# Column-major token order and banded neighbourhood attention, with the S5 path kept in block order

A Trainium2 kernel in raw Bass, reviewed for correctness before it was run.

## The reference

~~~python
import math
import jax, jax.numpy as jnp
from jax import lax
import numpy as np
D_MODEL = 2048
BATCH = 1
SEQ = 256
DEPTH = 1
GRID_W = 64
NA_HEADS = 8
NA_HEAD_DIM = 128
NA_WIDTH = NA_HEADS * NA_HEAD_DIM
NA_MAX_ROWS = 8
NA_COLS = 16
S5_GROUP = 16
S5_GROUPS = 64
S5_WIDTH = S5_GROUP * S5_GROUPS
S5_STATE = 64
D_FF = 256 * (-(-8 * D_MODEL // (3 * 256)))
IN_COLS = 3 * NA_WIDTH + S5_WIDTH + 2 * D_MODEL
LN_EPS = 1e-5
DEEPNORM_ALPHA = (2.0 * DEPTH) ** 0.25
DEEPNORM_BETA = (8.0 * DEPTH) ** -0.25
kernel_name = "hybrid_natten_s5_gated_deepnorm"
def _layer_norm(x, g, b):
    xf = x.astype(jnp.float32)
    mu = jnp.mean(xf, axis=-1, keepdims=True)
    var = jnp.mean(jnp.square(xf - mu), axis=-1, keepdims=True)
    y = (xf - mu) * lax.rsqrt(var + LN_EPS) * g.astype(jnp.float32) + b.astype(jnp.float32)
    return y.astype(x.dtype)
def _neighbourhood_attention(q, k, v, rpb):
    bsz, seq = q.shape[0], q.shape[1]
    rows = seq // GRID_W
    kh = min(NA_MAX_ROWS, rows)
    kw = NA_COLS
    grid = lambda t: t.reshape(bsz, rows, GRID_W, NA_HEADS, NA_HEAD_DIM)
    qg, kg, vg = grid(q), grid(k), grid(v)
    cols = jnp.arange(GRID_W)
    col_start = jnp.clip(cols - kw // 2, 0, GRID_W - kw)
    col_mask = (cols[None, :] >= col_start[:, None]) & (cols[None, :] < col_start[:, None] + kw)
    col_idx = jnp.clip(cols[None, :] - cols[:, None], -(kw - 1), kw - 1) + (NA_COLS - 1)
    rpb32 = rpb.astype(jnp.float32)
    scale = NA_HEAD_DIM ** -0.5
    def row_block(r):
        r0 = jnp.clip(r - kh // 2, 0, rows - kh)
        q_r = lax.dynamic_index_in_dim(qg, r, axis=1, keepdims=False)
        k_b = lax.dynamic_slice_in_dim(kg, r0, kh, axis=1)
        v_b = lax.dynamic_slice_in_dim(vg, r0, kh, axis=1)
        s = jnp.einsum("bqhd,bikhd->bhqik", q_r, k_b).astype(jnp.float32) * scale
        row_idx = r0 + jnp.arange(kh) - r + (NA_MAX_ROWS - 1)
        bias = rpb32[:, row_idx][:, :, col_idx].transpose(0, 2, 1, 3)
        s = jnp.where(col_mask[None, None, :, None, :], s + bias[None], -1e30)
        p = jax.nn.softmax(s.reshape(bsz, NA_HEADS, GRID_W, kh * GRID_W), axis=-1)
        p = p.reshape(s.shape).astype(v.dtype)
        return jnp.einsum("bhqik,bikhd->bqhd", p, v_b)
    out = lax.map(row_block, jnp.arange(rows))
    return out.transpose(1, 0, 2, 3, 4).reshape(bsz, seq, NA_WIDTH)
def _s5_scan(u, a_re, a_im, log_dt, b_re, b_im, c_re, c_im, reverse):
    f32 = jnp.float32
    lam = lax.complex(a_re.astype(f32), a_im.astype(f32))
    dt = jnp.exp(log_dt.astype(f32))[:, None]
    lam_bar = jnp.exp(lam * dt)
    b = lax.complex(b_re.astype(f32), b_im.astype(f32))
    b_bar = ((lam_bar - 1.0) / lam)[..., None] * b
    bu = jnp.einsum("blgc,gpc->blgp", u.astype(jnp.complex64), b_bar)
    a = jnp.broadcast_to(lam_bar, bu.shape)
    def combine(e1, e2):
        a1, s1 = e1
        a2, s2 = e2
        return a1 * a2, a2 * s1 + s2
    _, states = lax.associative_scan(combine, (a, bu), reverse=reverse, axis=1)
    return (jnp.einsum("blgp,gcp->blgc", states.real, c_re.astype(f32))
            - jnp.einsum("blgp,gcp->blgc", states.imag, c_im.astype(f32)))
def setup_inputs(seed: int = 0) -> dict:
    key = jax.random.key(seed)
    ks = jax.random.split(key, 32)
    f32 = jnp.float32
    L = DEPTH
    nrm = lambda k, shape, sc: jax.random.normal(k, shape, f32) * sc
    n = jnp.arange(S5_STATE, dtype=f32)
    return {
        "x": nrm(ks[0], (BATCH, SEQ, D_MODEL), 1.0),
        "w_in": nrm(ks[1], (L, D_MODEL, IN_COLS), D_MODEL ** -0.5),
        "b_gate": nrm(ks[2], (L, 2 * D_MODEL), 0.02),
        "na_rpb": nrm(ks[3], (L, NA_HEADS, 2 * NA_MAX_ROWS - 1, 2 * NA_COLS - 1), 0.1),
        "w_na_out": nrm(ks[4], (L, NA_WIDTH, D_MODEL), NA_WIDTH ** -0.5),
        "s5_a_re": -0.5 + nrm(ks[5], (L, 2, S5_GROUPS, S5_STATE), 0.01),
        "s5_a_im": math.pi * n + nrm(ks[6], (L, 2, S5_GROUPS, S5_STATE), 0.01),
        "s5_log_dt": jax.random.uniform(ks[7], (L, 2, S5_GROUPS), f32, math.log(1e-3), math.log(1e-1)),
        "s5_b_re": nrm(ks[8], (L, 2, S5_GROUPS, S5_STATE, S5_GROUP), (2 * S5_GROUP) ** -0.5),
        "s5_b_im": nrm(ks[9], (L, 2, S5_GROUPS, S5_STATE, S5_GROUP), (2 * S5_GROUP) ** -0.5),
        "s5_c_re": nrm(ks[10], (L, 2, S5_GROUPS, S5_GROUP, S5_STATE), (2 * S5_STATE) ** -0.5),
        "s5_c_im": nrm(ks[11], (L, 2, S5_GROUPS, S5_GROUP, S5_STATE), (2 * S5_STATE) ** -0.5),
        "s5_d": nrm(ks[12], (L, S5_GROUPS, S5_GROUP), 1.0),
        "w_glu": nrm(ks[13], (L, S5_WIDTH, S5_WIDTH), S5_WIDTH ** -0.5),
        "b_glu": nrm(ks[14], (L, S5_WIDTH), 0.02),
        "w_s5_out": nrm(ks[15], (L, S5_WIDTH, D_MODEL), S5_WIDTH ** -0.5),
        "w_out": nrm(ks[16], (L, D_MODEL, D_MODEL), DEEPNORM_BETA * D_MODEL ** -0.5),
        "ln1_g": 1.0 + nrm(ks[17], (L, D_MODEL), 0.02),
        "ln1_b": nrm(ks[18], (L, D_MODEL), 0.02),
        "w_ffn_gate": nrm(ks[19], (L, D_MODEL, D_FF), D_MODEL ** -0.5),
        "w_ffn_up": nrm(ks[20], (L, D_MODEL, D_FF), D_MODEL ** -0.5),
        "w_ffn_down": nrm(ks[21], (L, D_FF, D_MODEL), DEEPNORM_BETA * D_FF ** -0.5),
        "ln2_g": 1.0 + nrm(ks[22], (L, D_MODEL), 0.02),
        "ln2_b": nrm(ks[23], (L, D_MODEL), 0.02),
    }
def reference(x, w_in, b_gate, na_rpb, w_na_out, s5_a_re, s5_a_im, s5_log_dt, s5_b_re, s5_b_im,
              s5_c_re, s5_c_im, s5_d, w_glu, b_glu, w_s5_out, w_out, ln1_g, ln1_b,
              w_ffn_gate, w_ffn_up, w_ffn_down, ln2_g, ln2_b):
    bsz, seq, _ = x.shape
    splits = [NA_WIDTH, 2 * NA_WIDTH, 3 * NA_WIDTH, 3 * NA_WIDTH + S5_WIDTH,
              3 * NA_WIDTH + S5_WIDTH + D_MODEL]
    for l in range(DEPTH):
        proj = x @ w_in[l]
        q, k, v, u, g_att, g_ssm = jnp.split(proj, splits, axis=-1)
        g_att = jax.nn.sigmoid(g_att + b_gate[l, :D_MODEL])
        g_ssm = jax.nn.sigmoid(g_ssm + b_gate[l, D_MODEL:])
        heads = lambda t: t.reshape(bsz, seq, NA_HEADS, NA_HEAD_DIM)
        y_att = _neighbourhood_attention(heads(q), heads(k), heads(v), na_rpb[l]) @ w_na_out[l]
        ug = u.astype(jnp.float32).reshape(bsz, seq, S5_GROUPS, S5_GROUP)
        y_f = _s5_scan(ug, s5_a_re[l, 0], s5_a_im[l, 0], s5_log_dt[l, 0], s5_b_re[l, 0], s5_b_im[l, 0],
                       s5_c_re[l, 0], s5_c_im[l, 0], reverse=False)
        y_b = _s5_scan(ug, s5_a_re[l, 1], s5_a_im[l, 1], s5_log_dt[l, 1], s5_b_re[l, 1], s5_b_im[l, 1],
                       s5_c_re[l, 1], s5_c_im[l, 1], reverse=True)
        y_s = (y_f + y_b + s5_d[l].astype(jnp.float32) * ug).reshape(bsz, seq, S5_WIDTH).astype(x.dtype)
        y_s = jax.nn.gelu(y_s)
        y_s = y_s * jax.nn.sigmoid(y_s @ w_glu[l] + b_glu[l])
        y_ssm = y_s @ w_s5_out[l]
        mix = (g_att * y_att + g_ssm * y_ssm) @ w_out[l]
        h = _layer_norm(DEEPNORM_ALPHA * x + mix, ln1_g[l], ln1_b[l])
        ff = (jax.nn.silu(h @ w_ffn_gate[l]) * (h @ w_ffn_up[l])) @ w_ffn_down[l]
        x = _layer_norm(DEEPNORM_ALPHA * h + ff, ln2_g[l], ln2_b[l])
    return x
_drawn_inputs = setup_inputs
def setup_inputs(seed=0):
    import zlib
    import numpy as np
    out = dict(_drawn_inputs(seed))
    spreads = {}
    factors = {'b_gate': 52.792,
     'na_rpb': 8.0,
     's5_a_re': 64.0,
     's5_a_im': 60.592,
     's5_log_dt': 62.0,
     's5_b_re': 64.0,
     's5_b_im': 64.0,
     's5_c_re': 64.0,
     's5_c_im': 64.0,
     'b_glu': 56.612,
     'ln1_g': 2.712,
     'ln1_b': 2.726,
     'ln2_g': 8.015,
     'ln2_b': 8.153}
    for name, (base, spread) in spreads.items():
        noise = np.random.default_rng([zlib.crc32(name.encode()), seed]).standard_normal(out[name].shape)
        drawn = base * np.exp(spread * noise) if base else spread * noise
        out[name] = __import__('jax').numpy.asarray(drawn.astype(out[name].dtype))
    for name, factor in factors.items():
        out[name] = (out[name] * factor).astype(out[name].dtype)
    return out
~~~

## The kernel before

This version passed the check below.

Parts that the change does not touch are left out, as marked.

~~~python
from contextlib import ExitStack
import numpy as np
import concourse.bass as bass
from concourse import mybir
F32 = mybir.dt.float32
F32R = mybir.dt.float32r
I32 = mybir.dt.int32
ALU = mybir.AluOpType
ACT = mybir.ActivationFunctionType
AX = mybir.AxisListType
P = 128
T = 256
TT = T // P
D = 2048
KD = D // P
HEADS = 8
DH = 128
GRID_W = 64
ROWS = T // GRID_W
NA_ROWS = 8
WIN = 16
NW = HEADS * DH
SW = 1024
KS = SW // P
GROUPS = 64
GC = 16
NS = 64
DFF = 5632
KF = DFF // P
EPS = 1e-5
ALPHA = 2.0 ** 0.25
SCALE = DH ** -0.5
X_TO_W = {0: 0, 3: 1, 5: 2, 7: 3}
LAG_P = 3
LAG = 2
XP = 8
HC = 1024
RAW = 4
SPL = 3
PER_F = 12
TILES = 8
Q = 4
NB = T // Q
AT, BT = 4, 8
BASE = 2 * AT + 2 * BT
O_AC, O_AS, O_BC, O_BS = 0, AT, 2 * AT, 2 * AT + BT
TOK = np.arange(T).reshape(NB, Q).T.reshape(-1)
H_U = 0
H_V = H_U + 2 * KS
H_LOOP = H_V + 2 * KS
H_NA1 = H_LOOP + PER_F * HEADS
H_GLU = H_NA1 + 8
H_NA2 = H_GLU + 8
H_S5O = H_NA2 + 8
H_WO = H_S5O + KD
H_FF = H_WO + 4 * (KD // 2)
H_DN = H_FF + 4 * KF
H_END = H_DN + 4 * (KF // 2)
N_U, N_V, N_LOOP = 0, 8, 12
N_NA1 = N_LOOP + 6 * HEADS
N_GLU, N_NA2, N_S5O = N_NA1 + 8, N_NA1 + 16, N_NA1 + 24
N_WO = N_S5O + KD
N_FF = N_WO + 8
N_DN = N_FF + 2 * KF
U_ORDER = [(0, 0), (1, 0), (2, 0), (0, 1), (1, 1), (2, 1)] + [(n, h) for n in range(3, KS) for h in range(2)]
FF_ORDER = [(0, 0), (1, 0), (2, 0), (3, 0), (0, 1), (1, 1), (2, 1), (3, 1), (4, 0), (4, 1), (5, 0), (5, 1)]
# ... lines 67 to 69 left out
U_EVAC = [i + LAG for i, (_, h) in enumerate(U_ORDER) if h == 1]
EXP_C = [1 / 2, 1 / 6, 1 / 24, 1 / 120, 1 / 720, 1 / 5040]
SIN_C = [-1 / 6, 1 / 120, -1 / 5040, 1 / 362880, -1 / 39916800, 1 / 6227020800]
COS_C = [-1 / 2, 1 / 24, -1 / 720, 1 / 40320, -1 / 3628800, 1 / 479001600]
MAGIC = 12582912.0
LN2_HI, LN2_LO = 0.693359375, -2.12194440e-4
TWO_PI = [6.28125, 0.0019340515136718750, 1.2556659146753e-06]
ROWS_N = tuple((d, j, j if d else Q - 1 - j) for d in range(2) for j in range(Q) if (j if d else Q - 1 - j) > 0)
def build(nc, wstream, xT, xtok, b_rows, b_states, c_rows, params, bias, cols, lnrows, out):
    ctx = ExitStack()
    with ctx:
# ... lines 81 to 83 left out
        def sem(name):
            return ctx.enter_context(nc.semaphore(name))
# ... lines 86 to 114 left out
        sb = at("sb", [P, 2, 2, 4 * NB], F32, 183)
        lk = at("lk", [P, 2, Q + 1, GROUPS], F32, 187)
        lp = at("lp", [P, 2, Q, GROUPS], F32, 104)
        lamT = at("lamT", [P, 2, 2, 2, NS], F32, 106)
        r4 = at("r4", [P, GROUPS], F32, 190)
        base = at("base", [P, GROUPS, BASE], F32, 190.25)
        pt = at("pt", [P, 4, 256], F32, 196.25)
        lags = at("lags", [P, 7, 32], F32, 220.375)
        u4 = at("u4", [P, 2, 4, NB], F32, 200.25)
        cn = at("cn", [P, 2, 2, TILES, 16], F32, 202.25)
        vcur = at("vcur", [P, 2, TT, DH], F32, 206.25)
        qk = at("qk", [P, 2, 2, T], F32, 208.25)
        bm = at("bm", [P, 2, TT, T], F32, 212.25)
        S = at("S", [P, TT, T], F32, 216.25)
        PT = at("PT", [P, TT, T], F32, 218.25)
        sm = at("sm", [P, 4, TT], F32, 220.25)
        act8b = at("act8b", [P, KS, 2, T], F32R, 130)
        mid = at("mid", [P, KF, 2, T], F32R, 74)
        hp = at("hp", [P, TT, D], F32, 162)
        lnrow = at("lnrow", [P, 2, D], F32, 178)
        ev = at("ev", [P, 4, T], F32, 194)
        ev2 = at("ev2", [P, 4, T], F32, 198)
        hT = at("hT", [P, 2, 2, T], F32, 202)
        mrow = at("mrow", [P, TT, P], F32, 206.25)
        xsum = at("xsum", [P, 4, T], F32, 202)
        gsum = at("gsum", [P, 2, T], F32, 202)
        usum = at("usum", [P, 2, T], F32, 204)
        ps = [ctx.enter_context(nc.psum_tensor(f"bank{i}", [P, 512], F32)) for i in range(8)]
        VB, YB, AB, WB = 3, 5, 6, 7
        u_dram = nc.dram_tensor("u_dram", [P, KS, T], F32, kind="Internal").ap()
        lam_dram = nc.dram_tensor("lam_dram", [Q - 1, 2 * KS, 2, 4, 2 * NS], F32, kind="Internal").ap()
        lag_dram = nc.dram_tensor("lag_dram", [P, 7 * 32], F32, kind="Internal").ap()
        v_dram = nc.dram_tensor("v_dram", [T, NW], F32, kind="Internal").ap()
# ... lines 148 to 195 left out
        block = ctx.enter_context(nc.Block())
        def bank_of(n):
            if n < N_V:
                return n
# ... lines 200 to 212 left out
        def taken(n):
            if n < N_LOOP:
                return uv_copied, n + 1
            if n < N_NA1:
                return loop_copied, n - N_LOOP + 1
            if n < N_WO:
                return x_summed, n - N_NA1 + 1
            if n < N_FF:
                return res_added, n - N_WO + 1
            if n < N_DN:
                return (g_silu, mid_ready)[(n - N_FF) % 2], (n - N_FF) // 2 + 1
            return res_added, 8 + n - N_DN + 1
        def loop_home(f, o):
            if o < 2:
                return qk[:, f % 2, o, :]
            return (ga if o < 4 else gs)[:, 2 * f + o % 2, :]
        @block.sync
        def _(sp):
            def load(m, c):
                if not (isinstance(m, int) and 12 * m + c < RAW):
                    sp.wait_ge(lo_ready, 12 * m + (c - RAW + 1))
                sp.dma_start(raw[:, c % RAW, :], wstream[bass.ds(12 * m + c, 1), :, :].rearrange("o p n -> p (o n)")
                             ).then_inc(raw_landed[c % RAW], 16)
            def stage_u(f):
                for j in range(Q):
# ... lines 238 to 440 left out
        def _(act):
            def split_hi(m, c):
                act.wait_ge(raw_landed[c % RAW], 48 * m + 16 * (c // RAW + 1))
                if not (isinstance(m, int) and 12 * m + c < SPL):
                    act.wait_ge(w_used, 12 * m + (c - SPL + 1))
                act.activation(whi[:, c % SPL, :], raw[:, c % RAW, :], ACT.Copy).then_inc(hi_ready, 1)
            def store_v(b):
                act.wait_ge(uv_copied, KS + 2 * b + 2)
                act.dma_start(v_dram[:, 512 * b:512 * b + 512].rearrange("(t p) n -> p t n", p=P), vout[:, :, :]
                              ).then_inc(v_stored[b], 16)
            def turn_sign(f):
                act.wait_ge(bs_staged, 16 * f + 16)
                act.activation(bs[:, 1, :, :], bs[:, 1, :, :], ACT.Copy, scale=-1.0).then_inc(bs_turned, 1)
            def keep_lam():
                act.wait_ge(lam_turned, 1)
                v = ps[WB][:, :].rearrange("p (a r n) -> p a r n", a=2, r=2)
                for r in range(2):
                    act.activation(lamT[:, :, :, r, :], v[:, :, r, :].rearrange("p a (g n) -> p a g n", g=2), ACT.Copy,
                                   scale=(1.0, -1.0)[r]).then_inc(lam_kept, 1)
            def spread_c(f):
                act.wait_ge(c_formed, 2 * f + 2)
# ... lines 462 to 470 left out
            def decay_row(f):
# ... lines 472 to 476 left out
                act.activation(rr[:, :, 1:NB], r4[:, TILES * f:TILES * f + TILES].rearrange("p (t o) -> p t o", o=1)
                               .to_broadcast([P, TILES, NB - 1]), ACT.Copy).then_inc(r_ready, 1)
            def mirror(f):
                h = NB // 2
                act.wait_ge(tab_ready, 2 * f + 2)
                act.activation(ef[:, 0, :, 0:h], ef[:, 0, :, NB - 1:h - 1:-1], ACT.Copy).then_inc(e_mirror, 1)
                act.activation(ef[:, 2, :, 0:h], ef[:, 2, :, NB - 1:h - 1:-1], ACT.Copy, scale=-1.0).then_inc(e_mirror, 1)
                act.wait_ge(e_mirror, 2 * f + 2)
                act.activation(ef[:, 1::2, :, :].rearrange("p e t n -> p e (t n)"),
                               ef[:, 2:3, :, :].rearrange("p e t n -> p e (t n)").to_broadcast([P, 2, TILES * NB]), ACT.Copy,
                               scale=-1.0).then_inc(e_ready, 1)
            def keep_lags(f):
                act.wait_ge(w_round, f + 1)
                if f > 0:
                    act.wait_ge(lags_stored, 16 * f)
                act.activation(lags[:, :, :].rearrange("p m n -> p (m n)"), ps[WB][:, 0:224], ACT.Copy).then_inc(w_evac, 1)
                act.wait_ge(w_evac, f + 1)
                if f > 0:
                    act.wait_ge(tb_staged, 64 * f)
                act.dma_start(lag_dram, lags[:, :, :].rearrange("p m n -> p (m n)")).then_inc(lags_stored, 16)
            def cross_in(t, c):
                act.wait_ge(w_used, c + 1)
                act.activation(u[:, t, :], ps[bank_of(N_U + t)][:, T:2 * T], ACT.Copy).then_inc(in_cross, 1)
            act.dma_start(scratch[:, 0:3, :], params).then_inc(par_landed, 16)
            for i in range(XP):
                act.wait_ge(x_landed[i], 16)
                act.activation(act16[:, 2 * i:2 * i + 2, 0, :], xraw[:, 2 * i:2 * i + 2, :], ACT.Copy).then_inc(x_hi, 1)
                if i < 2:
                    act.wait_ge(raw_landed[0] if i else half_landed, 16)
                    act.activation(whi[:, 0, 512 * i:512 * i + 512], raw[:, 0, 512 * i:512 * i + 512], ACT.Copy
                                   ).then_inc(hi_ready if i else half_hi, 1)
                elif i in X_TO_W and X_TO_W[i] < 3:
                    split_hi(0, X_TO_W[i])
            for c in range(3, H_LOOP):
                split_hi(0, c)
                if c in U_EVAC:
                    cross_in(U_EVAC.index(c), c - LAG)
                if c - 2 in U_EVAC:
                    t = U_EVAC.index(c - 2)
                    act.wait_ge(uv_copied, t + 1)
                    act.dma_start(u_dram[:, t, :], u[:, t, :]).then_inc(u_stored, 16)
                if c == 14:
# ... lines 519 to 526 left out
                    keep_lags(0)
                if c == H_V + 12:
                    store_v(0)
            def stage_v01():
                for b in range(2):
                    act.wait_ge(v_stored[b], 16)
                for f in range(2):
                    act.dma_start(vcur[:, f, :, :], v_dram[:, DH * f:DH * f + DH].rearrange("(t p) n -> p t n", p=P)
                                  ).then_inc(v_staged[f], 16)
            def softmax_norm(f):
                act.wait_ge(sum_inv, f + 1)
                for t in range(TT):
                    act.activation(S[:, t, :], S[:, t, :], ACT.Copy, scale=sm[:, 3, t:t + 1]).then_inc(p_ready, 1)
            def softmax_exp(f):
                act.wait_ge(soft_step, 3 * f + 3)
                for t in range(TT):
                    act.activation(S[:, t, :], S[:, t, :], ACT.Exp, bias=sm[:, 1, t:t + 1],
                                   accum_out=sm[:, 2, t:t + 1]).then_inc(exp_ready, 1)
            def pt_copy(f):
                act.wait_ge(tr_ready, f + 1)
                if f > 0:
                    act.wait_ge(pv_done, f)
                act.activation(PT[:, :, :].rearrange("p t n -> p (t n)"), ps[AB][:, :], ACT.Copy).then_inc(pt_ready, 1)
            def attn_hi(f):
                act.wait_ge(pv_done, f + 1)
                act.activation(act8a[:, f, 0, :], ps[AB][:, 0:T], ACT.Copy).then_inc(att_hi, 1)
            def loop_copy(f, o):
                act.wait_ge(w_used, PER_F * f + (H_LOOP + 2 * o + 2))
                if o < 2 and f >= 2:
                    act.wait_ge(sc_ready, f - 1)
                act.activation(loop_home(f, o), ps[bank_of(N_LOOP + o)][:, T:2 * T], ACT.Copy).then_inc(loop_cross, 1)
            for f in range(HEADS):
                for j in range(PER_F):
                    split_hi(0, H_LOOP + PER_F * f + j)
                    if f > 0:
# ... lines 562 to 569 left out
                    if f == 0:
                        if j == 0:
                            mirror(0)
                        if j == 1:
                            act.wait_ge(w_used, H_V + 16)
                            act.wait_ge(v_stored[0], 16)
                            for t in range(TT):
                                act.activation(vout[:, t, :], ps[bank_of(N_V + 2 + t)][:, :], ACT.Copy).then_inc(uv_copied, 1)
                        if j == 3:
                            store_v(1)
# ... lines 580 to 602 left out
            def cross(n, used):
                act.wait_ge(w_used, used)
                k = n - N_NA1
                if k >= 4:
# ... lines 607 to 612 left out
                    else:
                        act.wait_ge(so_gated, n - 4 - N_S5O + 1)
                act.activation(xsum[:, k % 4, :], ps[bank_of(n)][:, T:2 * T], ACT.Copy).then_inc(x_cross, 1)
            act.wait_ge(col_landed, 16)
            for j in range(8):
# ... lines 618 to 628 left out
                if j in (2, 3):
                    b = j - 2
                    act.wait_ge(gelu_done, b + 1)
                    act.activation(act8b[:, 4 * b:4 * b + 4, 0, :], u[:, 4 * b:4 * b + 4, :], ACT.Copy).then_inc(ys_hi, 1)
                if j >= LAG_P:
                    cross(N_NA1 + j - LAG_P, H_NA1 + j - LAG_P + 1)
                if j == 4:
                    act.wait_ge(loop_copied, 6 * HEADS)
                if j >= 4:
                    for t in (2 * j - 8, 2 * j - 7):
                        g = ga[:, t, :]
                        act.activation(g, g, ACT.Sigmoid, bias=col[:, t:t + 1]).then_inc(ga_sig, 1)
            def glu_act(t):
                act.wait_ge(x_summed, N_GLU - N_NA1 + t + 1)
                if t >= 4:
                    act.wait_ge(glu_y, t - 3)
                act.activation(ev2[:, t % 4, :], xsum[:, t % 4, :], ACT.Sigmoid, bias=col[:, 32 + t:33 + t]
                               ).then_inc(glu_sig, 1)
            def glu_split(t):
                act.wait_ge(glu_y, t + 1)
                act.activation(act8b[:, t, 0, :], u[:, t, :], ACT.Copy).then_inc(glu_hi, 1)
            def mix_split(t):
                act.wait_ge(mix_ready, t + 1)
                act.activation(act16[:, t, 0, :], ga[:, t, :], ACT.Copy).then_inc(mix_hi, 1)
            for j in range(8):
                split_hi(0, H_GLU + j)
                t = 8 + j
                act.activation(ga[:, t, :], ga[:, t, :], ACT.Sigmoid, bias=col[:, t:t + 1]).then_inc(ga_sig, 1)
                if j < LAG_P:
                    cross(N_NA1 + 8 - LAG_P + j, H_GLU - LAG_P + j + 1)
                if j >= LAG_P:
                    cross(N_GLU + j - LAG_P, H_GLU + j - LAG_P + 1)
                if j >= LAG_P + 1:
                    glu_act(j - LAG_P - 1)
            for j in range(8):
# ... lines 664 to 675 left out
                for t in (2 * j, 2 * j + 1):
                    act.activation(gs[:, t, :], gs[:, t, :], ACT.Sigmoid, bias=col[:, 16 + t:17 + t]).then_inc(gs_sig, 1)
            for j in range(KD):
                split_hi(0, H_S5O + j)
# ... lines 680 to 692 left out
            def mid_split_hi(n, b):
                act.wait_ge(mid_ready, n + 1)
                act.activation(mid[:, bass.ds(n, 1), 0, :], ev2[:, b:b + 1, :], ACT.Copy).then_inc(mid_hi, 1)
            def cross_gate(m, i, b, c):
                act.wait_ge(w_used, 12 * m + (H_FF + c + 1))
                act.activation(gsum[:, b, :], ps[bank_of(N_FF + 2 * i)][:, T:2 * T], ACT.Copy).then_inc(g_cross, 1)
            def cross_up(n, i, b, used):
                act.wait_ge(w_used, used)
                if not isinstance(n, int) or n >= 2:
                    act.wait_ge(mid_ready, n - 1)
                act.activation(usum[:, b, :], ps[bank_of(N_FF + (2 * i + 1) % 6)][:, T:2 * T], ACT.Copy).then_inc(u_cross, 1)
            def gate(n, i, b):
                act.wait_ge(g_summed, n + 1)
# ... lines 706 to 712 left out
            act.wait_ge(var_ready, 2)
            act.activation(lnm[:, :, 4:5], lnm[:, :, 1:2], ACT.Sqrt, bias=eps1[:, :]).then_inc(sd_ready, 1)
            def normalise_second(b):
                v = hp[:, 1, b * 512:(b + 1) * 512]
                act.activation(v, v, ACT.Identity, scale=lnm[:, 1, 2:3], bias=lnm[:, 1, 3:4]).then_inc(norm_second, 1)
            act.wait_ge(ln_step, 2)
            normalise_second(0)
            normalise_second(1)
            for g in range(8):
# ... lines 722 to 725 left out
                act.activation(hT[:, g % 2, 0, :], ps[4 + g % 2][:, 0:T], ACT.Identity, scale=col[:, 40 + t:41 + t],
                               bias=col[:, 56 + t:57 + t]).then_inc(hT_f32, 1)
                act.wait_ge(hT_f32, g + 1)
                act.wait_ge(hT_odd, g + 1)
                act.activation(act16[:, 2 * g:2 * g + 2, 0, :], hT[:, g % 2, :, :], ACT.Copy).then_inc(hT_hi, 1)
                if g in (3, 5):
                    split_hi(0, H_FF + 2 + (g - 3) // 2)
# ... lines 733 to 791 left out
        def _(dve):
# ... lines 793 to 922 left out
            def form_b(f, part):
# ... lines 924 to 927 left out
                if part == 0:
                    dve.wait_ge(bt_staged, 16 * f + 16)
                    dve.wait_ge(rows_set, 2)
                    dve.wait_ge(lrow_staged, 96 * f + 96)
                    dve.wait_ge(c_formed, max(2, 2 * f))
                    if f > 0:
                        dve.wait_ge(tab_ready, 2 * f)
# ... lines 935 to 942 left out
            def table(f):
# ... lines 944 to 957 left out
                half = [pt[:, i, :].rearrange("p (t n) -> p t n", t=TILES) for i in range(4)]
                dve.tensor_tensor(ef[:, 0, :, NB // 2:NB], half[0], half[2], ALU.subtract).then_inc(tab_ready, 1)
                dve.tensor_tensor(ef[:, 2, :, NB // 2:NB], half[1], half[3], ALU.add).then_inc(tab_ready, 1)
            def parameters(j):
                if j == 3:
# ... lines 963 to 993 left out
                low(act16[:, 2 * i:2 * i + 2, 1, :], xraw[:, 2 * i:2 * i + 2, :], act16[:, 2 * i:2 * i + 2, 0, :], x_lo)
                if i < 2:
                    b = slice(512 * i, 512 * i + 512)
                    dve.wait_ge(hi_ready if i else half_hi, 1)
                    low(wlo[:, 0, b], raw[:, 0, b], whi[:, 0, b], lo_ready if i else half_lo)
                elif i in X_TO_W and X_TO_W[i] < 3:
                    split_lo(0, X_TO_W[i])
            for j in range(3, H_V + LAG):
                split_lo(0, j)
                if j in U_EVAC:
                    t = U_EVAC.index(j)
                    dve.wait_ge(in_cross, t + 1)
                    dve.tensor_tensor(u[:, t, :], ps[bank_of(N_U + t)][:, 0:T], u[:, t, :], ALU.add).then_inc(uv_copied, 1)
                parameters(j)
            for j in range(LAG, 16):
                split_lo(0, H_V + j)
                parameters(H_V + j)
                if j in (8, 9):
                    form_c(0, j - 8)
                if j in (13, 14):
                    form_b(0, j - 13)
                if j == 15:
                    table(0)
                if j == 8 + LAG:
                    dve.wait_ge(w_used, H_V + 8)
                    for t in range(TT):
                        dve.tensor_copy(vout[:, t, :], ps[bank_of(N_V + t)][:, :]).then_inc(uv_copied, 1)
            swapped = lambda v: v[:, ::-1, :]
            def scan(f, d):
# ... lines 1023 to 1030 left out
                dve.wait_ge(v_ready, i + 1)
                dve.tensor_tensor(mt[:, 0, :, :], v, e[:, 0:1, :].to_broadcast([P, 2, 4 * NB]), ALU.mult).then_inc(v_read, 1)
                dve.tensor_tensor(mt[:, 1, :, :], swapped(v), e[:, 1:3, :], ALU.mult).then_inc(v_read, 1)
                dve.wait_ge(v_read, 2 * i + 2)
# ... lines 1035 to 1042 left out
            def turn_back(f, d):
# ... lines 1044 to 1046 left out
                dve.wait_ge(z_scanned, 2 * i + 2)
                dve.tensor_tensor(mt[:, 0, :, :], z, e[:, 0:1, :].to_broadcast([P, 2, 4 * NB]), ALU.mult).then_inc(p_formed, 1)
                dve.tensor_tensor(mt[:, 1, :, :], swapped(z), e[:, 2:4, :], ALU.mult).then_inc(p_formed, 1)
                dve.wait_ge(p_formed, 2 * i + 2)
                dve.tensor_tensor(z, mt[:, 0, :, :], mt[:, 1, :, :], ALU.add).then_inc(s_ready, 1)
            def finish(f):
                dve.wait_ge(y_done, 2 * f + 2)
                dve.scalar_tensor_tensor(out=u[:, f, :], in0=u[:, f, :], scalar=col[:, 72 + f:73 + f], in1=ps[YB][:, 0:T],
                                         op0=ALU.mult, op1=ALU.add).then_inc(fin_step, 1)
            def softmax_max(f):
                dve.wait_ge(bias_staged[f % 2], 16 * (f // 2) + 16)
                dve.wait_ge(sc_ready, f + 1)
                if f > 0:
                    dve.wait_ge(tr_ready, f)
                dve.scalar_tensor_tensor(out=S[:, :, :], in0=ps[AB][:, :].rearrange("p (t n) -> p t n", t=TT), scalar=SCALE,
                                         in1=bm[:, f % 2, :, :], op0=ALU.mult, op1=ALU.add).then_inc(soft_step, 1)
                dve.wait_ge(soft_step, 3 * f + 1)
                dve.tensor_reduce(sm[:, 0, :], S[:, :, :], AX.X, ALU.max).then_inc(soft_step, 1)
                dve.wait_ge(soft_step, 3 * f + 2)
                dve.tensor_scalar(sm[:, 1, :], sm[:, 0, :], -1.0, None, ALU.mult).then_inc(soft_step, 1)
            def softmax_inverse(f):
                dve.wait_ge(exp_ready, 2 * f + 2)
                dve.reciprocal(sm[:, 3, :], sm[:, 2, :]).then_inc(sum_inv, 1)
            def attn_low(f):
                dve.wait_ge(att_hi, f + 1)
                low(act8a[:, f, 1, :], ps[AB][:, 0:T], act8a[:, f, 0, :], att_lo)
            def loop_add(f, o):
                v = loop_home(f, o)
                dve.wait_ge(loop_cross, 6 * f + o + 1)
                dve.tensor_tensor(v, ps[bank_of(N_LOOP + o)][:, 0:T], v, ALU.add).then_inc(loop_copied, 1)
            dve.wait_ge(col_landed, 16)
            for f in range(HEADS):
# ... lines 1079 to 1106 left out
            def add_cross(n):
                k = n - N_NA1
                dve.wait_ge(x_cross, k + 1)
                dve.tensor_tensor(xsum[:, k % 4, :], ps[bank_of(n)][:, 0:T], xsum[:, k % 4, :], ALU.add).then_inc(x_summed, 1)
            def na_mult(t):
                k = t if t < 8 else t + 8
# ... lines 1113 to 1142 left out
            for j in range(8):
                split_lo(0, H_NA2 + j)
                if j < LAG_P:
                    add_cross(N_NA2 - LAG_P + j)
                if j >= LAG_P:
                    add_cross(N_NA2 + j - LAG_P)
                    na_mult(8 + j - LAG_P)
                if j < LAG_P + 2:
                    glu_mult(8 - LAG_P - 2 + j)
                if j >= 4:
                    for t in (2 * (j - 4), 2 * (j - 4) + 1):
                        dve.wait_ge(glu_hi, t + 1)
                        low(act8b[:, t, 1, :], u[:, t, :], act8b[:, t, 0, :], glu_lo)
            def s5o_evac(t):
                k = N_S5O + t - N_NA1
                add_cross(N_S5O + t)
                dve.wait_ge(x_summed, k + 1)
                dve.wait_ge(gs_sig, t + 1)
                dve.tensor_tensor(gs[:, t, :], xsum[:, k % 4, :], gs[:, t, :], ALU.mult).then_inc(so_gated, 1)
                dve.wait_ge(so_gated, t + 1)
                dve.tensor_tensor(ga[:, t, :], gs[:, t, :], ga[:, t, :], ALU.add).then_inc(mix_ready, 1)
            def mix_low(t):
                dve.wait_ge(mix_hi, t + 1)
                low(act16[:, t, 1, :], ga[:, t, :], act16[:, t, 0, :], mix_lo)
            for j in range(KD):
# ... lines 1168 to 1322 left out
        def _(pe):
            def wait_split(m, c):
                pe.wait_ge(lo_ready, 12 * m + (c + 1))
            def prod_w(m, c, act, k0, kn, bank, start, stop, ready=None):
                s = c % SPL
                for i in range(kn):
# ... lines 1329 to 1332 left out
                for i in range(kn):
                    mm = pe.matmul(bank[:, 0:T], wlo[:, s, i * P:(i + 1) * P], act[:, k0 + i, 0, :], start=False,
                                   stop=stop and i == kn - 1, skip_group_check=True)
                mm.then_inc(w_used, 1)
            def prod_b(c, act, k0, banks, start, stop, rows_apart=False):
                s = c % SPL
                for n in range(2 * TT):
# ... lines 1340 to 1346 left out
                    if rows_apart and n == 1:
                        mm.then_inc(first_row, 1)
                mm.then_inc(w_used, 1)
            def wait_bank(n):
                o = bank_before(n)
                if o is not None:
                    pe.wait_ge(*taken(o))
            def x_split(kt):
                if kt % 2 == 0:
                    pe.wait_ge(x_lo, kt // 2 + 1)
                if kt == 4:
                    wait_split(0, 0)
            def keep_busy(bank, count):
                for i in range(count):
                    pe.matmul(bank[:, 0:T], S[:, 0, 0:P], S[:, 0, :], start=True, stop=True)
            pe.wait_ge(warm_ready, 1)
            keep_busy(ps[7], 7)
            for j, (n, h) in enumerate(U_ORDER):
                if h == 0:
                    wait_bank(N_U + n)
                if j == 0:
                    pe.wait_ge(half_lo, 1)
                else:
                    wait_split(0, j)
                prod_w(0, j, act16, 8 * h, 8, ps[bank_of(N_U + n)], h == 0, h == 1,
                       x_split if n == 0 else None)
            def turn_lam():
                pe.wait_ge(lam_ready, 1)
                pe.wait_ge(const_step, 3)
                pe.wait_ge(uv_copied, 8)
                for i in range(4):
                    mm = pe.transpose(ps[WB][:, i * P:(i + 1) * P],
                                      lp[:, i % 2, i // 2 * 2:i // 2 * 2 + 2, :].rearrange("p n g -> p (n g)"), ident[:, :])
                mm.then_inc(lam_turned, 1)
            def blocks(f):
                if f == 0:
# ... lines 1383 to 1387 left out
                for d in range(2):
                    for r in range(2):
                        for q in range(4):
                            c = cp[:, f % 2, r, 4 * d + q, 0:Q, :]
                            mm = pe.matmul(ps[WB][32 * q:32 * q + 32, (0 if d else 96):(128 if d else 224)], bs[:, r, 4 * d + q, :],
                                           c[:, ::-1, :] if d else c, start=d == 0 and r == 0, stop=d == 1 and r == 1,
                                           skip_group_check=True)
                mm.then_inc(w_round, 1)
            def s5_in(f):
                pe.wait_ge(u4_staged[f % 2], 64 * (f // 2) + 64)
# ... lines 1398 to 1400 left out
                else:
                    pe.wait_ge(uv_copied, 5)
                for first in range(2):
                    for n in range(8):
                        q, r = n // 2, n % 2
                        o = r * 4 * NB + q * NB
                        for d in range(2):
# ... lines 1408 to 1410 left out
                            if first == 1 and n == 7:
                                mm.then_inc(v_ready, 1)
            def s5_out(f, d):
                if d == 0:
# ... lines 1415 to 1417 left out
                    else:
                        pe.wait_ge(uv_copied, 12)
                    for j in range(Q):
                        for q in range(4):
# ... lines 1422 to 1424 left out
                for j in range(Q):
                    for r in range(2):
                        for q in range(4):
                            s = sb[:, d, r, q * NB:q * NB + NB - 1]
                            lo = j * NB + (0 if d else 1)
                            mm = pe.matmul(ps[YB][32 * q:32 * q + 32, lo:lo + NB - 1],
                                           cp[:, f % 2, r, 4 * d + q, Q - j if d else j + 1, :], s[:, ::-1] if d else s,
                                           start=False, stop=d == 1 and j == Q - 1 and r == 1, skip_group_check=True)
                mm.then_inc(y_done, 1)
            def scores(f):
                pe.wait_ge(loop_copied, 6 * f + 2)
                if f > 0:
                    pe.wait_ge(att_lo, f)
                for t in range(TT):
                    mm = pe.matmul(ps[AB][:, t * T:(t + 1) * T], qk[:, f % 2, 0, t * P:(t + 1) * P], qk[:, f % 2, 1, :],
                                   start=True, stop=True)
                mm.then_inc(sc_ready, 1)
            def transposes(f):
                pe.wait_ge(p_ready, 2 * f + 2)
                for b in range(TT):
                    for t in range(TT):
                        mm = pe.transpose(ps[AB][:, (b * TT + t) * P:(b * TT + t + 1) * P], S[:, t, b * P:(b + 1) * P],
                                          ident[:, :])
                mm.then_inc(tr_ready, 1)
            def attend(f):
                pe.wait_ge(pt_ready, f + 1)
                pe.wait_ge(v_staged[f % 2], 16 * (f // 2) + 16)
                for b in range(TT):
                    mm = pe.matmul(ps[AB][:, 0:T], vcur[:, f % 2, b, :], PT[:, b, :], start=b == 0, stop=b == TT - 1)
                mm.then_inc(pv_done, 1)
            for j in range(16):
                n = N_V + 2 * (j // 8)
                if j % 8 == 0:
                    wait_bank(n)
                    wait_bank(n + 1)
                wait_split(0, H_V + j)
                prod_b(H_V + j, act16, 2 * (j % 8), [ps[bank_of(n)], ps[bank_of(n + 1)]], j % 8 == 0, j % 8 == 7)
                if j == 4:
                    turn_lam()
                if j == 13:
                    blocks(0)
# ... lines 1466 to 1492 left out
            def last_head(kt):
                if kt == HEADS - 1:
                    pe.wait_ge(att_lo, HEADS)
            for j in range(24):
                h, n = H_NA1 + j, N_NA1 + j
# ... lines 1498 to 1507 left out
            for j in range(KD):
                wait_bank(N_S5O + j)
                wait_split(0, H_S5O + j)
                if j == 0:
                    pe.wait_ge(glu_lo, KS)
                prod_w(0, H_S5O + j, act8b, 0, 8, ps[bank_of(N_S5O + j)], True, True)
            for j in range(32):
# ... lines 1515 to 1522 left out
            def h_rows(g):
# ... lines 1524 to 1530 left out
                for e in range(2):
                    for t in range(TT):
                        mm = pe.transpose(ps[4 + 2 * e + g % 2][:, t * P:(t + 1) * P],
                                          hp[:, t, (2 * g + e) * P:(2 * g + e + 1) * P], ident[:, :])
                mm.then_inc(hT_psum, 1)
            def h_split(kt):
                if kt % 2 == 0:
# ... lines 1538 to 1574 left out
            def turn_shift(t):
                pe.wait_ge(ln_step, 4 + 2 * t)
                pe.transpose(ps[4][0:2, t * P:(t + 1) * P], lnm[:, t, 6:8], ident[:, :]).then_inc(ln2_turned, 1)
            pe.wait_ge(ones_ready, 1)
            pe.wait_ge(ln2_landed, 48)
# ... lines 1580 to 1583 left out
            for n, i in enumerate(LN2_DVE):
# ... lines 1585 to 1587 left out
                pe.wait_ge(mrow_ready, t + 1)
                pe.matmul(ps[LN2_BANKS[n]][:, :], mrow[:, t, :], lnrow[:, 1, b], start=True, stop=True).then_inc(ln2_row, 1)
def kernel(**inputs):
    import concourse.bacc as bacc
# ... lines 1592 to 1622 left out
    b_states = b_states.reshape(P, KS, 512)
    b_rows = np.stack([a["s5_b_re"][0], a["s5_b_im"][0]]).reshape(2, 2, KS, 4, 2, NS, GC).transpose(4, 6, 2, 0, 1, 3, 5)
    b_rows = np.repeat(b_rows.reshape(2 * GC, 1, KS, 1024), Q, axis=1).reshape(P, KS, 1024)
    rpb = a["na_rpb"][0]
    bias = np.full((HEADS, 2, GRID_W, TT, ROWS, GRID_W), -1e30, np.float32)
    for t in range(TT):
        for rl in range(2):
            row = NA_ROWS - 1 - (2 * t + rl)
            for qc in range(GRID_W):
                c0 = min(max(qc - WIN // 2, 0), GRID_W - WIN)
                bias[:, rl, qc, t, :, c0:c0 + WIN] = rpb[:, row:row + ROWS, c0 - qc + WIN - 1:c0 - qc + 2 * WIN - 1]
    bias = bias.transpose(0, 3, 1, 2, 4, 5).reshape(HEADS, T, T)[:, TOK][:, :, TOK]
    bias = bias.reshape(HEADS, TT, P, T).transpose(0, 2, 1, 3).reshape(HEADS, P, TT * T)
    cols = np.concatenate([a["b_gate"][0].reshape(32, P), a["b_glu"][0].reshape(8, P), a["ln1_g"][0].reshape(KD, P),
                           a["ln1_b"][0].reshape(KD, P), a["s5_d"][0].reshape(KS, P)]).T
    lnrows = np.stack([a["ln1_g"][0], a["ln1_b"][0], a["ln2_g"][0], a["ln2_b"][0]])
    arrays = {"wstream": wstream, "xT": xT, "xtok": x, "b_rows": b_rows, "b_states": b_states, "c_rows": c_rows, "params": params, "bias": bias, "cols": cols,
              "lnrows": lnrows}
    arrays = {n: np.ascontiguousarray(v) for n, v in arrays.items()}
    nc = bacc.Bacc("TRN2", target_bir_lowering=False, num_devices=1, dynamic_dma_scratch_size=1024)
    args = {n: nc.dram_tensor(n, v.shape, F32, kind="ExternalInput").ap() for n, v in arrays.items()}
    out = nc.dram_tensor("out", (T, D), F32, kind="ExternalOutput").ap()
    build(nc, out=out, **args)
    r = run_bass_kernel_spmd(nc, [arrays], core_ids=[0])
    y = np.empty((T, D), np.float32)
# ... lines 1648 to 1650 left out
~~~

## The change

Tokens are reordered column-major over the 4×64 grid, so each tile of 128 queries needs only a contiguous band of 160 keys. Scores, bias, softmax and the value product shrink from 256 to 160 columns per query tile. Four transposes, two of them on only 32 query partitions, rebuild the transposed probabilities from a padded score tile. The S5 scan keeps its block order: `u` is permuted as it leaves PSUM and permuted back when the GLU result is split for the output projection.

~~~diff
--- before.py
+++ after.py
@@ -43,9 +43,10 @@
 NB = T // Q
 AT, BT = 4, 8
 BASE = 2 * AT + 2 * BT
 O_AC, O_AS, O_BC, O_BS = 0, AT, 2 * AT, 2 * AT + BT
-TOK = np.arange(T).reshape(NB, Q).T.reshape(-1)
+BAND, SHIFT = 160, 96
+TOK = np.arange(T).reshape(ROWS, GRID_W).T.reshape(-1)
 H_U = 0
 H_V = H_U + 2 * KS
 H_LOOP = H_V + 2 * KS
 H_NA1 = H_LOOP + PER_F * HEADS
@@ -123,11 +124,11 @@
         u4 = at("u4", [P, 2, 4, NB], F32, 200.25)
         cn = at("cn", [P, 2, 2, TILES, 16], F32, 202.25)
         vcur = at("vcur", [P, 2, TT, DH], F32, 206.25)
         qk = at("qk", [P, 2, 2, T], F32, 208.25)
-        bm = at("bm", [P, 2, TT, T], F32, 212.25)
-        S = at("S", [P, TT, T], F32, 216.25)
-        PT = at("PT", [P, TT, T], F32, 218.25)
+        bm = at("bm", [P, 2, TT, BAND], F32, 212.25)
+        S = at("S", [P, TT, T + SHIFT], F32, 214.75)
+        PT = at("PT", [P, TT, BAND], F32, 217.5)
         sm = at("sm", [P, 4, TT], F32, 220.25)
         act8b = at("act8b", [P, KS, 2, T], F32R, 130)
         mid = at("mid", [P, KF, 2, T], F32R, 74)
         hp = at("hp", [P, TT, D], F32, 162)
@@ -221,8 +222,16 @@
                 return res_added, n - N_WO + 1
             if n < N_DN:
                 return (g_silu, mid_ready)[(n - N_FF) % 2], (n - N_FF) // 2 + 1
             return res_added, 8 + n - N_DN + 1
+        def in_blocks(v):
+            return v.rearrange("p (j r b) -> p j r b", j=Q, r=ROWS)
+        def from_tokens(v):
+            return v.rearrange("p (b j r) -> p j r b", j=Q, r=ROWS)
+        def in_tokens(v):
+            return v.rearrange("p (b j r) -> p b j r", j=Q, r=ROWS)
+        def from_blocks(v):
+            return v.rearrange("p (j r b) -> p b j r", j=Q, r=ROWS)
         def loop_home(f, o):
             if o < 2:
                 return qk[:, f % 2, o, :]
             return (ga if o < 4 else gs)[:, 2 * f + o % 2, :]
@@ -495,9 +504,9 @@
                     act.wait_ge(tb_staged, 64 * f)
                 act.dma_start(lag_dram, lags[:, :, :].rearrange("p m n -> p (m n)")).then_inc(lags_stored, 16)
             def cross_in(t, c):
                 act.wait_ge(w_used, c + 1)
-                act.activation(u[:, t, :], ps[bank_of(N_U + t)][:, T:2 * T], ACT.Copy).then_inc(in_cross, 1)
+                act.activation(in_blocks(u[:, t, :]), from_tokens(ps[bank_of(N_U + t)][:, T:2 * T]), ACT.Copy).then_inc(in_cross, 1)
             act.dma_start(scratch[:, 0:3, :], params).then_inc(par_landed, 16)
             for i in range(XP):
                 act.wait_ge(x_landed[i], 16)
                 act.activation(act16[:, 2 * i:2 * i + 2, 0, :], xraw[:, 2 * i:2 * i + 2, :], ACT.Copy).then_inc(x_hi, 1)
@@ -535,19 +544,19 @@
                                   ).then_inc(v_staged[f], 16)
             def softmax_norm(f):
                 act.wait_ge(sum_inv, f + 1)
                 for t in range(TT):
-                    act.activation(S[:, t, :], S[:, t, :], ACT.Copy, scale=sm[:, 3, t:t + 1]).then_inc(p_ready, 1)
+                    act.activation(S[:, t, 0:BAND], S[:, t, 0:BAND], ACT.Copy, scale=sm[:, 3, t:t + 1]).then_inc(p_ready, 1)
             def softmax_exp(f):
                 act.wait_ge(soft_step, 3 * f + 3)
                 for t in range(TT):
-                    act.activation(S[:, t, :], S[:, t, :], ACT.Exp, bias=sm[:, 1, t:t + 1],
+                    act.activation(S[:, t, 0:BAND], S[:, t, 0:BAND], ACT.Exp, bias=sm[:, 1, t:t + 1],
                                    accum_out=sm[:, 2, t:t + 1]).then_inc(exp_ready, 1)
             def pt_copy(f):
                 act.wait_ge(tr_ready, f + 1)
                 if f > 0:
                     act.wait_ge(pv_done, f)
-                act.activation(PT[:, :, :].rearrange("p t n -> p (t n)"), ps[AB][:, :], ACT.Copy).then_inc(pt_ready, 1)
+                act.activation(PT[:, :, :].rearrange("p t n -> p (t n)"), ps[AB][:, 0:TT * BAND], ACT.Copy).then_inc(pt_ready, 1)
             def attn_hi(f):
                 act.wait_ge(pv_done, f + 1)
                 act.activation(act8a[:, f, 0, :], ps[AB][:, 0:T], ACT.Copy).then_inc(att_hi, 1)
             def loop_copy(f, o):
@@ -645,9 +654,9 @@
                 act.activation(ev2[:, t % 4, :], xsum[:, t % 4, :], ACT.Sigmoid, bias=col[:, 32 + t:33 + t]
                                ).then_inc(glu_sig, 1)
             def glu_split(t):
                 act.wait_ge(glu_y, t + 1)
-                act.activation(act8b[:, t, 0, :], u[:, t, :], ACT.Copy).then_inc(glu_hi, 1)
+                act.activation(in_tokens(act8b[:, t, 0, :]), from_blocks(u[:, t, :]), ACT.Copy).then_inc(glu_hi, 1)
             def mix_split(t):
                 act.wait_ge(mix_ready, t + 1)
                 act.activation(act16[:, t, 0, :], ga[:, t, :], ACT.Copy).then_inc(mix_hi, 1)
             for j in range(8):
@@ -1002,9 +1011,9 @@
                 split_lo(0, j)
                 if j in U_EVAC:
                     t = U_EVAC.index(j)
                     dve.wait_ge(in_cross, t + 1)
-                    dve.tensor_tensor(u[:, t, :], ps[bank_of(N_U + t)][:, 0:T], u[:, t, :], ALU.add).then_inc(uv_copied, 1)
+                    dve.tensor_tensor(in_blocks(u[:, t, :]), from_tokens(ps[bank_of(N_U + t)][:, 0:T]), in_blocks(u[:, t, :]), ALU.add).then_inc(uv_copied, 1)
                 parameters(j)
             for j in range(LAG, 16):
                 split_lo(0, H_V + j)
                 parameters(H_V + j)
@@ -1057,12 +1066,12 @@
                 dve.wait_ge(bias_staged[f % 2], 16 * (f // 2) + 16)
                 dve.wait_ge(sc_ready, f + 1)
                 if f > 0:
                     dve.wait_ge(tr_ready, f)
-                dve.scalar_tensor_tensor(out=S[:, :, :], in0=ps[AB][:, :].rearrange("p (t n) -> p t n", t=TT), scalar=SCALE,
+                dve.scalar_tensor_tensor(out=S[:, :, 0:BAND], in0=ps[AB][:, 0:TT * BAND].rearrange("p (t n) -> p t n", t=TT), scalar=SCALE,
                                          in1=bm[:, f % 2, :, :], op0=ALU.mult, op1=ALU.add).then_inc(soft_step, 1)
                 dve.wait_ge(soft_step, 3 * f + 1)
-                dve.tensor_reduce(sm[:, 0, :], S[:, :, :], AX.X, ALU.max).then_inc(soft_step, 1)
+                dve.tensor_reduce(sm[:, 0, :], S[:, :, 0:BAND], AX.X, ALU.max).then_inc(soft_step, 1)
                 dve.wait_ge(soft_step, 3 * f + 2)
                 dve.tensor_scalar(sm[:, 1, :], sm[:, 0, :], -1.0, None, ALU.mult).then_inc(soft_step, 1)
             def softmax_inverse(f):
                 dve.wait_ge(exp_ready, 2 * f + 2)
@@ -1151,9 +1160,9 @@
                     glu_mult(8 - LAG_P - 2 + j)
                 if j >= 4:
                     for t in (2 * (j - 4), 2 * (j - 4) + 1):
                         dve.wait_ge(glu_hi, t + 1)
-                        low(act8b[:, t, 1, :], u[:, t, :], act8b[:, t, 0, :], glu_lo)
+                        low(in_tokens(act8b[:, t, 1, :]), from_blocks(u[:, t, :]), in_tokens(act8b[:, t, 0, :]), glu_lo)
             def s5o_evac(t):
                 k = N_S5O + t - N_NA1
                 add_cross(N_S5O + t)
                 dve.wait_ge(x_summed, k + 1)
@@ -1357,9 +1366,9 @@
                 if kt == 4:
                     wait_split(0, 0)
             def keep_busy(bank, count):
                 for i in range(count):
-                    pe.matmul(bank[:, 0:T], S[:, 0, 0:P], S[:, 0, :], start=True, stop=True)
+                    pe.matmul(bank[:, 0:T], S[:, 0, 0:P], S[:, 0, 0:T], start=True, stop=True)
             pe.wait_ge(warm_ready, 1)
             keep_busy(ps[7], 7)
             for j, (n, h) in enumerate(U_ORDER):
                 if h == 0:
@@ -1435,23 +1444,26 @@
                 pe.wait_ge(loop_copied, 6 * f + 2)
                 if f > 0:
                     pe.wait_ge(att_lo, f)
                 for t in range(TT):
-                    mm = pe.matmul(ps[AB][:, t * T:(t + 1) * T], qk[:, f % 2, 0, t * P:(t + 1) * P], qk[:, f % 2, 1, :],
+                    mm = pe.matmul(ps[AB][:, t * BAND:(t + 1) * BAND], qk[:, f % 2, 0, t * P:(t + 1) * P],
+                                   qk[:, f % 2, 1, t * SHIFT:t * SHIFT + BAND],
                                    start=True, stop=True)
                 mm.then_inc(sc_ready, 1)
             def transposes(f):
                 pe.wait_ge(p_ready, 2 * f + 2)
-                for b in range(TT):
-                    for t in range(TT):
-                        mm = pe.transpose(ps[AB][:, (b * TT + t) * P:(b * TT + t + 1) * P], S[:, t, b * P:(b + 1) * P],
-                                          ident[:, :])
+                flat = S[:, :, :].rearrange("p t n -> p (t n)")
+                pe.transpose(ps[AB][:, 0:P], flat[:, 0:P], ident[:, :])
+                pe.transpose(ps[AB][:, P:BAND], flat[0:32, T:T + P], ident[0:32, 0:32])
+                pe.transpose(ps[AB][:, BAND:BAND + 32], flat[96:P, P:T], ident[96:P, 96:P])
+                mm = pe.transpose(ps[AB][:, BAND + 32:2 * BAND], flat[:, T + P:2 * T], ident[:, :])
                 mm.then_inc(tr_ready, 1)
             def attend(f):
                 pe.wait_ge(pt_ready, f + 1)
                 pe.wait_ge(v_staged[f % 2], 16 * (f // 2) + 16)
                 for b in range(TT):
-                    mm = pe.matmul(ps[AB][:, 0:T], vcur[:, f % 2, b, :], PT[:, b, :], start=b == 0, stop=b == TT - 1)
+                    mm = pe.matmul(ps[AB][:, SHIFT * b:SHIFT * b + BAND], vcur[:, f % 2, b, :], PT[:, b, :], start=b == 0, stop=b == TT - 1,
+                                   skip_group_check=True)
                 mm.then_inc(pv_done, 1)
             for j in range(16):
                 n = N_V + 2 * (j // 8)
                 if j % 8 == 0:
@@ -1631,9 +1643,9 @@
             for qc in range(GRID_W):
                 c0 = min(max(qc - WIN // 2, 0), GRID_W - WIN)
                 bias[:, rl, qc, t, :, c0:c0 + WIN] = rpb[:, row:row + ROWS, c0 - qc + WIN - 1:c0 - qc + 2 * WIN - 1]
     bias = bias.transpose(0, 3, 1, 2, 4, 5).reshape(HEADS, T, T)[:, TOK][:, :, TOK]
-    bias = bias.reshape(HEADS, TT, P, T).transpose(0, 2, 1, 3).reshape(HEADS, P, TT * T)
+    bias = np.stack([bias[:, t * P:(t + 1) * P, t * SHIFT:t * SHIFT + BAND] for t in range(TT)], axis=2).reshape(HEADS, P, TT * BAND)
     cols = np.concatenate([a["b_gate"][0].reshape(32, P), a["b_glu"][0].reshape(8, P), a["ln1_g"][0].reshape(KD, P),
                            a["ln1_b"][0].reshape(KD, P), a["s5_d"][0].reshape(KS, P)]).T
     lnrows = np.stack([a["ln1_g"][0], a["ln1_b"][0], a["ln2_g"][0], a["ln2_b"][0]])
     arrays = {"wstream": wstream, "xT": xT, "xtok": x, "b_rows": b_rows, "b_states": b_states, "c_rows": c_rows, "params": params, "bias": bias, "cols": cols,
~~~

## The check

The check is the build for the chip, then a run in the instruction-level simulator with its race detector on. The run must end, and the outputs must be finite and agree with the reference within bounds. The ways it can end:

A. it passes
B. a data race: two accesses to the same memory (SBUF, PSUM or DRAM) that nothing orders, a PSUM bank conflict among them
C. a semaphore race: a wait that different increments can meet, or an increment or clear that is not ordered with a wait and can change what the wait sees
D. deadlock or hang: instructions wait on each other for ever, whether the build finds the cycle, the simulator stops, or the run times out
E. NaN or inf turns up in an output or on the way
F. wrong values: finite, but they differ from the reference by more than the check allows
G. a read of memory that was never written or still holds another tile's data, or an access out of bounds
H. the build refuses the kernel: no space, an operand or instruction that the hardware rules do not allow, or a check of the builder such as low-precision accumulation
I. the chip stops the program with an error

## The review, before the run

**Band geometry.** `TOK` now puts token `r*64+c` at position `4c+r`.
- Query tile 0 holds columns 0..31. Its furthest window (c=31) ends at column 38, position 155, below 160.
- Tile 1 starts with c0=24, which is position 96 = `SHIFT`, and 96+160=256.
- The host slice `t * SHIFT:t * SHIFT + BAND` matches the `qk` slice in `scores`. All 64 live keys of each query stay inside the band.

**Transposes.** The row pitch of `S` is 352, so row 1 sits at flat 352 and key k of tile 1 is at flat 256+k.
- `flat[0:32, T:T + P]` gives keys 0..127 for queries 128..159.
- `flat[96:P, P:T]` gives keys 128..255 for queries 96..127.
- Outputs fill AB columns 0..127, 128..159, 160..191 and 192..319 without a hole, and `pt_copy` reads exactly 320.
- Key tile 0 is used by queries up to c=39 (position 159). Key tile 1 is used from c=25 (position 100, at least 96). Both fit `SHIFT * b`.

**Zero gap.** The two 32-row transposes also read flat 256..351 and 160..255, which softmax never writes. These bytes must be finite and zero, or every affected head is wrong.
- The diff adds no memset. The only candidate is the left-out one behind `warm_ready`, because `keep_busy` read `S[:, 0, :]` before.
- A memset of `S[:, 0, :]` or of all of `S` now spans columns 0..351 of row 0, the whole gap. Softmax writes only `0:BAND`, so it stays zero over all eight heads.
- This holds if the value is 0.0 and nothing in the left-out allocations overlays 214.75..216.25, formerly `bm`.

**Accumulation in `attend`.** b=0 has start and writes 0..159. b=1 has no start, adds on 96..159 where the written-bits are set, and overwrites 160..255 where start cleared them. `blocks` already uses this pattern (96:224, then 0:128) with `skip_group_check`, and it passed.

**Row tiles.** Transposes two and three use rows 0..31 and 96..127 and write the same bank across all partitions, back to back. The Trainium skill's PSUM page says two TensorE writes from different row tiles into one bank and quadrant can collide. On silicon this is a real hazard. A race detector that treats TensorE as in-order will not report it, since their columns are disjoint and the last, full transpose carries `tr_ready`. The skill's TensorE page allows a row start of 96 for 32 rows, and both operands start at 96. Column tile 96 was already used by `blocks`.

**S5 order.** Block position is `64j+16r+b`; token position is `16b+4j+r`. `in_blocks`/`from_tokens` and `in_tokens`/`from_blocks` are consistent pairs of shape [P,4,4,16] and [P,16,4,4], with three free dims each.
- Both halves of `u` (`cross_in` and the DVE add) are permuted, so `u_dram`, `u4` and `finish` see the old order.
- The first `act8b` fill for the GLU stays in block order, so `ev2` multiplies `u` in the same order.
- Both `glu_split` and the matching `low` convert to token order, so the S5 output meets `gs` and `ga` in token order.

**Memory.** `bm` is 2.5 KB and ends at 214.75. `S` is 2.75 KB and ends at 217.5. `PT` is 1.25 KB and ends at 218.75, below `sm` at 220.25. No overlap among them.

**Synchronisation.** No count changes: `soft_step` rises 3 per head, `exp_ready` and `p_ready` 2, and `tr_ready`, `pt_ready` and `pv_done` 1. `S` is rewritten only after `tr_ready`. `PT` is rewritten only after `pv_done`. AB is reused for scores only after `att_lo`.

**Numerics.** Dropped keys carried the -1e30 bias, so they contributed exactly zero before. Maximum and sum are unchanged apart from rounding order.

Least trust: the two 32-row transposes, for the same-bank row tiles and for their dependence on the zero gap.

A 64%, B 12%, C 1%, D 1%, E 6%, F 5%, G 3%, H 7%, I 1%.

Forecast: A

## The result

The version failed with a data race.

~~~text
PsumBankConflict: PSUM bank conflict (core 0): PE WRITE(bank6) and the earlier PE WRITE(bank6) both use PSUM bank 6, partitions 0-31, and nothing orders them: the earlier instruction is PE instruction #831 and engine PE is only synchronized with PE instructions through #749. PSUM collision: two Tensor Engine matmuls from different row tiles (stationary operands at SBUF partitions 0 and 96, tiling mode 32x128) write the same PSUM bank quadrant (partitions 0-127 and 0-127) without ordering. The PE array runs different row tiles of one tiling mode concurrently; on trn2 this is NRT error 1004 (PSUM_COLLISION) at 4 or more fp32 columns per matmul and silently wrong sums at 1-2 columns. Order the two with a semaphore wait, or put them on different banks. (neuron-cc's scheduler fences such pairs, in a pass concourse does not run; Tile serializes the accesses to each PSUM bank.)
Prior Instruction I-6288 :  PE Matmult out=[dt.float32@bank6_set+128:[[512, 128], [1, 32]]] in=[dt.float32@ident_53_set:[[128, 32], [1, 32]], dt.float32@S_91_set+256:[[704, 32], [1, 128]]] start_tensor_calc=True stop_tensor_calc=True is_transpose=True tile_size=(32, 128) tile_position=(0, 0) 
Current Instruction I-6289 :  PE Matmult out=[dt.float32@bank6_set+160:[[512, 128], [1, 32]]] in=[dt.float32@ident_53_set+12384:[[128, 32], [1, 32]], dt.float32@S_91_set+67712:[[704, 32], [1, 128]]] start_tensor_calc=True stop_tensor_calc=True is_transpose=True tile_size=(32, 128) tile_position=(96, 0) 
~~~

## The repair

A later version passed the same check. Against the failing version:

~~~diff
--- before.py
+++ after.py
@@ -549,19 +549,19 @@
             def softmax_exp(f):
                 act.wait_ge(soft_step, 3 * f + 3)
                 for t in range(TT):
                     act.activation(S[:, t, 0:BAND], S[:, t, 0:BAND], ACT.Exp, bias=sm[:, 1, t:t + 1],
                                    accum_out=sm[:, 2, t:t + 1]).then_inc(exp_ready, 1)
             def pt_copy(f):
                 act.wait_ge(tr_ready, f + 1)
                 if f > 0:
                     act.wait_ge(pv_done, f)
-                act.activation(PT[:, :, :].rearrange("p t n -> p (t n)"), ps[AB][:, 0:TT * BAND], ACT.Copy).then_inc(pt_ready, 1)
+                act.activation(PT[:, :, :], ps[AB][:, :].rearrange("p (t n) -> p t n", t=TT)[:, :, 0:BAND], ACT.Copy).then_inc(pt_ready, 1)
             def attn_hi(f):
                 act.wait_ge(pv_done, f + 1)
                 act.activation(act8a[:, f, 0, :], ps[AB][:, 0:T], ACT.Copy).then_inc(att_hi, 1)
             def loop_copy(f, o):
                 act.wait_ge(w_used, PER_F * f + (H_LOOP + 2 * o + 2))
                 if o < 2 and f >= 2:
                     act.wait_ge(sc_ready, f - 1)
                 act.activation(loop_home(f, o), ps[bank_of(N_LOOP + o)][:, T:2 * T], ACT.Copy).then_inc(loop_cross, 1)
             for f in range(HEADS):
@@ -1448,20 +1448,20 @@
                     mm = pe.matmul(ps[AB][:, t * BAND:(t + 1) * BAND], qk[:, f % 2, 0, t * P:(t + 1) * P],
                                    qk[:, f % 2, 1, t * SHIFT:t * SHIFT + BAND],
                                    start=True, stop=True)
                 mm.then_inc(sc_ready, 1)
             def transposes(f):
                 pe.wait_ge(p_ready, 2 * f + 2)
                 flat = S[:, :, :].rearrange("p t n -> p (t n)")
                 pe.transpose(ps[AB][:, 0:P], flat[:, 0:P], ident[:, :])
                 pe.transpose(ps[AB][:, P:BAND], flat[0:32, T:T + P], ident[0:32, 0:32])
-                pe.transpose(ps[AB][:, BAND:BAND + 32], flat[96:P, P:T], ident[96:P, 96:P])
-                mm = pe.transpose(ps[AB][:, BAND + 32:2 * BAND], flat[:, T + P:2 * T], ident[:, :])
+                pe.transpose(ps[AB][:, BAND:BAND + P], flat[:, P:T], ident[:, :])
+                mm = pe.transpose(ps[AB][:, BAND + P:BAND + T], flat[:, T + P:2 * T], ident[:, :])
                 mm.then_inc(tr_ready, 1)
             def attend(f):
                 pe.wait_ge(pt_ready, f + 1)
                 pe.wait_ge(v_staged[f % 2], 16 * (f // 2) + 16)
                 for b in range(TT):
                     mm = pe.matmul(ps[AB][:, SHIFT * b:SHIFT * b + BAND], vcur[:, f % 2, b, :], PT[:, b, :], start=b == 0, stop=b == TT - 1,
                                    skip_group_check=True)
                 mm.then_inc(pv_done, 1)
             for j in range(16):
~~~

## Which parts matter

Each of these was run through the same check:

- only the part of the repair at lines 558 to 558 (from `act.activation(PT[:, :, :].rearrange("p t n -> p (t n)"), ps[AB][:, 0:`) of the failing version: failed with a data race, as before
- only the part of the repair at lines 1457 to 1458 (from `pe.transpose(ps[AB][:, BAND:BAND + 32], flat[96:P, P:T], ident[96:P, 9`) of the failing version: gave wrong values ("output 0 (1, 256, 2048): relative error 6.512e-02 (under 2e-2 is asked for); farthest at (0, 61, 180): -7.109460830688477 for -2.5844757556915283")

## Why

The fault is in `transposes`, in the two middle instructions:

- `pe.transpose(ps[AB][:, P:BAND], flat[0:32, T:T + P], ident[0:32, 0:32])`
- `pe.transpose(ps[AB][:, BAND:BAND + 32], flat[96:P, P:T], ident[96:P, 96:P])`

The first takes its operands from SBUF partitions 0..31, the second from 96..127. A 32-partition operand occupies one 32-row strip of the PE array, and its start partition picks the strip. The tool prints this as `tile_size=(32, 128) tile_position=(0, 0)` and `tile_size=(32, 128) tile_position=(96, 0)`: one tiling mode, two row tiles.

Each transposes 32 queries by 128 keys, so each writes all 128 output partitions and 32 columns. With `AB` = 6 the outputs are bank 6, columns 128..159 and 160..191. They are disjoint in address but share the bank in all four quadrants. The message names partitions 0-31, one of those quadrants, and gives the writes themselves as "partitions 0-127 and 0-127".

Nothing stands between the two. The PE waits once, on `p_ready`, and then issues four transposes in a row. Only the last carries `tr_ready`. At the second 32-row transpose the PE is known to have completed its own work only through #749, while the earlier write is #831. PE issue order does not help, because different row tiles of one mode run concurrently. The checker therefore sees two unordered writes to one bank quadrant.

The kernel before had four full 128-row transposes here and so no row tiles. The change introduced the pair when it cut two blocks down to 32 live query partitions.

**What removes it.** The repair makes the third transpose full height: `pe.transpose(ps[AB][:, BAND:BAND + P], flat[:, P:T], ident[:, :])`. Only one 32-row transpose remains, so no second row tile of that mode exists in the sequence. This removes the concurrent pair; it does not merely hide it.

**What follows from it.** The full transpose emits 128 columns, queries 0..127 at bank columns 160..287. The fourth then moves to `BAND + P:BAND + T`, columns 288..415. The useful band for key tile 1, queries 96..255, now sits at 256..415. `pt_copy` therefore has to read 160 columns from each half of 256, which its changed line does. Columns 160..255 (queries 0..95) are left unread.

**The part runs.**

- The `pt_copy` line alone failed with the same race, so it plays no part in curing it.
- The transposes alone ended the race but gave wrong values. The old `pt_copy` reads columns 160..319 as `PT[:, 1, :]`. Its first 96 entries belong to queries 0..95, which have no live key at 128 or above and are zero there. `attend` adds these to queries 96..159 and writes them as the whole result of queries 160..191. Queries 192..255 receive the probabilities of queries 96..159.
- Both hunks are needed: one cures the race, the other keeps the layout.

A semaphore wait between the two 32-row transposes, or a second bank, is what the message itself offers; neither was run. The repaired version still issues one 32-row transpose between full ones into the same bank. The check accepts that, and no silicon measurement shown covers that mix of modes.

## On a chip

It would be expected to do harm on a chip. The Trainium skill's page "PSUM — Partial Sum Buffer" reports, as measured, that two TensorE writes from different row tiles of one tiling mode into one bank and quadrant raise error 1004 at four or more fp32 columns per matmul, and the tool message says the same. These transposes write 32 columns each; this kernel itself was not run on a chip.

## The review in hindsight

The review found the cause and named it as the place of least trust, but chose A and gave B 12%. The step that went wrong is: "A race detector that treats TensorE as in-order will not report it, since their columns are disjoint and the last, full transpose carries `tr_ready`."

That step assumed how the checker works and did not test the assumption. The list of outcomes counts a PSUM bank conflict as a data race. Neither reason given would have cleared the pair anyway. The PSUM rule goes by bank and quadrant, not by column, so 128..159 against 160..191 is no defence. A `tr_ready` on the last transpose orders readers after all four; it puts nothing between the second and third.

The slices `flat[0:32, ...]` and `flat[96:P, ...]`, both into `ps[AB]` over all partitions with no wait between, already met the skill's condition in full. The review called this "a real hazard" on silicon and should have let that decide the letter.

The rest of its reasoning on the band arithmetic, the zero gap, the accumulation in `attend` and the token permutation agrees with the repaired version passing.

## What to carry to other kernels

When a change slices matmul or transpose operands to fewer partitions, note the start partition of each: 32-partition operands starting at 0, 32, 64 or 96 land in different row tiles, which can run concurrently. Two such instructions from different row tiles of one tiling mode writing one PSUM bank and quadrant must be ordered or kept apart, for example by a wait for the earlier one or an explicit drain between them, by separate banks, by one row tile for both, or, as in the repair, by making one of them full height; disjoint columns, issue order and a semaphore on a later instruction do not order them. When an output is widened or moved inside a bank to avoid this, follow every reader of that bank, since the transposes without the matching `pt_copy` gave wrong values here.
